# A change to a kernel

A Trainium2 kernel in raw Bass. Each change is traced through the code before it is run; then its result is given, and at the end why.

## The inputs

From the reference program:

~~~python
D_MODEL = 1024
BATCH = 1
SEQ = 512
DEPTH = 1
HEAD_DIM = 64
N_BRANCHES = 4
BRANCH_WIDTH = D_MODEL // 4
A_HEADS = BRANCH_WIDTH // HEAD_DIM
A_PATTERNS = ((128, 1), (512, 4), (2048, 16))
A_BLOCK = 128
B_HEADS = BRANCH_WIDTH // HEAD_DIM
B_LATENT = D_MODEL // 16
IDX_HEADS = 8
IDX_DIM = 32
TOPK_MAX = 256
TOPK_DIV = 4
Q_BLOCK = 128
C_HEADS = 4
C_KEY_DIM = 32
C_VAL_DIM = BRANCH_WIDTH // C_HEADS
C_GATE_RANK = 16
C_GATE_TAU = 16.0
C_CHUNK = 64
D_HEADS = 4
D_HEAD_SIZE = BRANCH_WIDTH // D_HEADS
D_DECAY_RANK = 16
D_ICLR_RANK = 16
D_GATE_RANK = 32
D_GN_EPS = 64e-5
D_IN_WIDTH = 3 * BRANCH_WIDTH + D_DECAY_RANK + D_ICLR_RANK + D_GATE_RANK
RPB_BUCKETS = 32
RPB_MAX_DIST = 2048
RPB_HEADS = A_HEADS + B_HEADS
MOE_GROUPS = 4
MOE_PER_GROUP = 8
MOE_EXPERTS = MOE_GROUPS * MOE_PER_GROUP
MOE_TOPK = 2
MOE_HIDDEN = 256
DN_ALPHA = (2 * DEPTH) ** 0.25
DN_BETA = (8 * DEPTH) ** -0.25
LN_EPS = 1e-5
IN_WIDTH = sum(w for _, w in IN_SPLITS)
DEPTH_2 = 2
GRID_W = 64
def setup_inputs(seed=0):
    out = dict(first_inputs(seed))
    for name, value in second_inputs(seed + 1).items():
        if name != "x":
            out[name + "_2"] = value
    return out
def setup_inputs(seed=0):
    import zlib
    import numpy as np
    out = dict(_drawn_inputs(seed))
    spreads = {}
    factors = {'b_kv_gain': 3.473,
     'c_norm_gain': 3.212,
     'd_w2': 3.517,
     'd_a0': 3.596,
     'd_k_k': 8.0,
     'd_k_a': 3.297,
     'd_gn_w': 4.162,
     'd_gn_b': 8.0,
     'router_g_bias': 6.278,
     'router_e_bias': 6.493,
     'norm_mem_g_2': 8.0,
     'ret_norm_g_2': 6.73,
     'pool_scale_2': 4.256,
     'na_q_norm_g_2': 8.0,
     'na_k_norm_g_2': 8.0,
     'na_rpb_2': 56.615,
     'mem_q_norm_g_2': 8.0,
     'mem_k_norm_g_2': 8.0,
     'norm_ffn_g_2': 2.965}
    for name, (base, spread) in spreads.items():
        noise = np.random.default_rng([zlib.crc32(name.encode()), seed]).standard_normal(out[name].shape)
        drawn = base * np.exp(spread * noise) if base else spread * noise
        out[name] = __import__('jax').numpy.asarray(drawn.astype(out[name].dtype))
    for name, factor in factors.items():
        out[name] = (out[name] * factor).astype(out[name].dtype)
    return out
~~~

## The kernel

This version passes the check below. Parts that the changes do not touch are left out, as marked.

~~~python
import math
from contextlib import ExitStack, contextmanager
import numpy as np
import concourse.bass as bass
from concourse import mybir
F32 = mybir.dt.float32
F32R = mybir.dt.float32r
ALU = mybir.AluOpType
ACT = mybir.ActivationFunctionType
AX = mybir.AxisListType
SEQ, D, FF, LAYERS, EXPERTS = 512, 1024, 2816, 2, 32
KT = D // 128
# ... lines 13 to 28 left out
_widths = dict(ident=128, ones=128, blk64=128, gla_mask=128, up_same=128, up_other=128, low_same=128, up=128,
# ... lines 30 to 35 left out
P1 = dict(ln_g=0, ln_b=16, kv_gain=32, a_bias=33, c_norm=34, mu=36, w0=43, a0=45, k_k=47, k_a=49, r_k=51, gn_w=53,
          gn_b=55)
P1_COLS = 57
P2 = dict(mix=0, mem=8, ffn=16, ret=24, pool=26, naq=28, nak=29, memq=30, memk=31, decay=32)
P2_COLS = 40
T1 = dict(aq=0, ak=2, bq=4, iq=6, ckv=8, ik=9, low=10, cq=11, ck=12, cg=13, dr=15, dk=17, dv=19)
T1_TILES = 21
T2 = dict(rq=0, rk=2, rg=4, pv=6, nq=8, nk=10, mq=12)
# ... lines 44 to 54 left out
class Stream:
# ... lines 56 to 86 left out
    def divide(self, pool):
        for c in range(self.n_split, self.to_split):
# ... lines 89 to 92 left out
            pool.tensor_tensor(self.hi[:, s, :], self.raw[:, s, :], self.zero[:, 0:1].to_broadcast([128, CHUNK]),
# ... lines 94 to 124 left out
def stage(k, *names, drained=False):
    nc = k.nc
    with ExitStack() as ctx:
        sems = [ctx.enter_context(nc.semaphore(n)) for n in names]
# ... lines 129 to 134 left out
def memory(k, **shapes):
    with ExitStack() as ctx:
        out = []
        for name, shape in shapes.items():
            dt = F32
            if shape[0] in ("r", "i"):
                dt, shape = (F32R if shape[0] == "r" else mybir.dt.int32), shape[1:]
            k.tensors += 1
            out.append(ctx.enter_context(k.nc.sbuf_tensor(f"{name}_{k.tensors}", [128, *shape], dt)))
        yield out[0] if len(out) == 1 else out
def const(k, name, rows=slice(0, 128)):
    return k.consts[rows, CONST[name]:CONST[name] + _widths[name]]
def split_start(k):
    names = ("zeroed", "consts_in", "x_in", "rounded_x", "split_x")
    def scalar(act, zeroed, consts_in, x_in, rounded_x, split_x):
        for t in range(KT):
            act.dma_start(k.res[:, t, :], k.dram["xT"][:, t, :]).then_inc(x_in, 16)
        act.dma_start(k.consts[:, :], k.dram["consts"]).then_inc(consts_in, 16)
        act.dma_start(k.par1[:, :], k.dram["params1"]).then_inc(consts_in, 16)
        act.dma_start(k.mats1[:, :], k.dram["mats1"]).then_inc(consts_in, 16)
        act.wait_ge(consts_in, 48)
    def gpsimd(pool, zeroed, *_):
        pool.wait_ge(zeroed, 1)
    def tensor(pe, t, zeroed, consts_in, x_in, rounded_x, split_x):
        pe.wait_ge(split_x, t + 1)
    def vector(dve, zeroed, consts_in, x_in, rounded_x, split_x):
        dve.memset(k.ws.zero[:, :], 0.0).then_inc(zeroed, 1)
        dve.memset(k.eps[:, 0:1], 1e-5).then_inc(zeroed, 1)
        dve.memset(k.eps[:, 1:2], 1e-6).then_inc(zeroed, 1)
        dve.memset(k.eps[:, 2:3], 64e-5).then_inc(zeroed, 1)
        dve.memset(k.eps[:, 3:4], 1.0).then_inc(zeroed, 1)
        dve.memset(k.eps[:, 4:5], 1e-5 / ALPHA ** 2).then_inc(zeroed, 1)
        for t in range(KT):
            if t == 0:
                dve.wait_ge(x_in, 16 * KT)
            dve.tensor_copy(k.xh[:, t, :], k.res[:, t, :]).then_inc(rounded_x, 1)
            dve.wait_ge(rounded_x, t + 1)
            dve.tensor_tensor(k.xl[:, t, :], k.res[:, t, :], k.xh[:, t, :].bitcast(F32), ALU.subtract).then_inc(
                split_x, 1)
    return names, dict(scalar=scalar, gpsimd=gpsimd, tensor=tensor, vector=vector)
def project(k, tiles, out, token_major, moving=None, n_moving=SEQ, first=None, aside=None):
    ws = k.ws
    moving = moving or (k.xh, k.xl)
    nt = n_moving // 128
    ws.plan(tiles * KT + sum(KT * w // 128 for _, w in token_major))
    first_names, first_run = first or ((), {})
    aside_names, aside_run = aside or ((), {})
    with stage(k, "product_ready", "product_copied", "rows_ready", "rows_copied", *first_names, *aside_names) as (
            block, product_ready, product_copied, rows_ready, rows_copied, *sems):
        first_sems, aside_sems = sems[:len(first_names)], sems[len(first_names):]
        @block.sync
        def _(sp):
            if "sync" in first_run:
                first_run["sync"](sp, *first_sems)
            if "loads" in aside_run:
                aside_run["loads"](sp, *aside_sems)
            ws.load(sp)
        @block.scalar
        def _(act):
            if "scalar" in first_run:
                first_run["scalar"](act, *first_sems)
            if "scalar" in aside_run:
                aside_run["scalar"](act, *aside_sems)
        @block.gpsimd
        def _(pool):
            if "gpsimd" in first_run:
                first_run["gpsimd"](pool, *first_sems)
            ws.divide(pool)
        @block.tensor
        def _(pe):
            if "tensor_start" in first_run:
                first_run["tensor_start"](pe, *first_sems)
            for j in range(tiles):
                if j >= 2:
                    pe.wait_ge(product_copied, j - 1)
                for t in range(KT):
                    if j == 0 and "tensor" in first_run:
                        first_run["tensor"](pe, t, *first_sems)
                    last = ws.product(pe, k.bank[j % 2][:, 0:n_moving],
                                      (moving[0][:, t, 0:n_moving], moving[1][:, t, 0:n_moving]), t == 0, t == KT - 1)
# ... lines 215 to 220 stand in the diff
                for t in range(KT):
                    still = [(moving[0][:, t, 128 * q:128 * q + 128], moving[1][:, t, 128 * q:128 * q + 128])
                             for q in range(nt)]
                    last = ws.product_tm(pe, [k.bank[4 + q][:, 0:width] for q in range(nt)], still, width // 128,
                                         t == 0, t == KT - 1)
                last.then_inc(rows_ready, 1)
        @block.vector
        def _(dve):
            if "vector" in first_run:
                first_run["vector"](dve, *first_sems)
            for j in range(tiles):
                dve.wait_ge(product_ready, j + 1)
                dve.tensor_copy(out[:, j, 0:n_moving], k.bank[j % 2][:, 0:n_moving]).then_inc(product_copied, 1)
                if j == tiles // 2 and "vector" in aside_run:
                    aside_run["vector"](dve, *aside_sems)
            for m, (rows, width) in enumerate(token_major):
                dve.wait_ge(rows_ready, m + 1)
                for q in range(nt):
                    last = dve.tensor_copy(rows[:, q, :], k.bank[4 + q][:, 0:width])
                last.then_inc(rows_copied, 1)
@contextmanager
def norm_buffers(k, n=SEQ, mean=False):
    with memory(k, nrm=((13 if mean else 4), n)) as b:
        yield b[:, 0:2, :], b[:, 0:3, :], b[:, 3, :], b[:, 4, :] if mean else None, b[:, 5:13, :] if mean else None
def norm_programs(k, src, gain, bias, eps, mean, buffers, hi=None, lo=None, out=None, n=SEQ, loads=()):
    ones = const(k, "ones")
    sq, y, rstd, mu, cent = buffers
    x = cent if mean else src
    names = ("summed", "mean_ready", "centred", "squared", "square_used", "log_ready", "rstd_ready", "norm_scaled",
             "norm_rounded", "tile_done", "norm_order", "loads_in")
    def sync(sp, summed, mean_ready, centred, squared, square_used, log_ready, rstd_ready, scaled,
             rounded, tile_done, order, loads_in):
        for dst, from_dram in loads:
            sp.dma_start(dst, from_dram).then_inc(loads_in, 16)
    def tensor_start(pe, summed, mean_ready, centred, squared, square_used, log_ready, rstd_ready, scaled,
                     rounded, tile_done, order, loads_in):
        if mean:
            for t in range(KT):
                last = pe.matmul(k.bank[0][:, 0:n], ones, src[:, t, :], start=t == 0, stop=t == KT - 1)
            last.then_inc(summed, 1)
        for t in range(KT):
            pe.wait_ge(squared, t + 1)
            pe.matmul(k.bank[1][:, 0:n], ones, sq[:, t % 2, :], start=t == 0, stop=t == KT - 1).then_inc(
                square_used, 1)
    def tensor(pe, t, summed, mean_ready, centred, squared, square_used, log_ready, rstd_ready, scaled,
               rounded, tile_done, order, loads_in):
        pe.wait_ge(tile_done, t + 1)
    def scalar(act, summed, mean_ready, centred, squared, square_used, log_ready, rstd_ready, scaled,
               rounded, tile_done, order, loads_in):
        for t in range(KT):
            if mean:
                act.wait_ge(centred, t + 1)
            if t >= 2:
                act.wait_ge(square_used, t - 1)
            act.activation(sq[:, t % 2, :], x[:, t, :], ACT.Square).then_inc(squared, 1)
        act.wait_ge(square_used, KT)
        act.activation(rstd, k.bank[1][:, 0:n], ACT.Ln, scale=1.0 / D, bias=eps).then_inc(log_ready, 1)
        act.wait_ge(log_ready, 1)
        act.activation(rstd, rstd, ACT.Exp, scale=-0.5).then_inc(rstd_ready, 1)
        if hi is not None:
            if loads:
                act.wait_ge(loads_in, 16 * len(loads))
            for t in range(KT):
                act.wait_ge(scaled, t + 1)
                act.activation(hi[:, t, :], y[:, t % 3, :], ACT.Identity, scale=gain(t),
                               bias=0.0 if bias is None else bias(t)).then_inc(rounded, 1)
    def vector(dve, summed, mean_ready, centred, squared, square_used, log_ready, rstd_ready, scaled,
               rounded, tile_done, order, loads_in):
        if mean:
            dve.wait_ge(summed, 1)
            dve.tensor_scalar(mu, k.bank[0][:, 0:n], 1.0 / D, None, ALU.mult).then_inc(mean_ready, 1)
            dve.wait_ge(mean_ready, 1)
            for t in range(KT):
                dve.tensor_tensor(cent[:, t, :], src[:, t, :], mu, ALU.subtract).then_inc(centred, 1)
        dve.wait_ge(rstd_ready, 1)
        if loads:
            dve.wait_ge(loads_in, 16 * len(loads))
        for i in range(KT + 1):
            if i < KT:
                if i >= 3:
                    dve.wait_ge(tile_done, i - 2)
                dve.tensor_tensor(y[:, i % 3, :], x[:, i, :], rstd, ALU.mult).then_inc(scaled, 1)
            t = i - 1
            if t < 0:
                continue
            dve.wait_ge(scaled, t + 1)
            if out is not None:
                last = dve.tensor_scalar(out[:, t, :], y[:, t % 3, :], gain(t), bias(t), ALU.mult, ALU.add)
                if hi is not None:
                    last.then_inc(order, 1)
                    dve.wait_ge(order, t + 1)
                    dve.wait_ge(rounded, t + 1)
                    last = dve.tensor_tensor(lo[:, t, :], out[:, t, :], hi[:, t, :].bitcast(F32), ALU.subtract)
            else:
                dve.wait_ge(rounded, t + 1)
                last = dve.scalar_tensor_tensor(lo[:, t, :], y[:, t % 3, :], gain(t), hi[:, t, :].bitcast(F32),
                                                ALU.mult, ALU.subtract)
            last.then_inc(tile_done, 1)
    return names, dict(sync=sync, tensor_start=tensor_start, tensor=tensor, scalar=scalar, vector=vector)
# ... lines 320 to 341 left out
def merge(k, scale_residual, x_dram=None):
    ws = k.ws
    with memory(k, yh=("r", KT, SEQ), yl=("r", KT, SEQ), mh=("r", KT, SEQ), ml=("r", KT, SEQ), sig=(2, SEQ),
# ... lines 345 to 428 left out
def attention(k, units, outs, strip_loads=(), strips_per=1):
# ... lines 430 to 436 left out
    with memory(k, att_p=(3, SEQ), att_t=(2, SEQ), att_s=(3, 4)) as (prob, probt, small), \
# ... lines 438 to 468 left out
                    last.then_inc(turned, 1)
                w = i - 3
                if w >= 0:
                    u = units[w]
                    pe.wait_ge(turned_copied, w + 1)
                    if u["pair"] >= 2:
                        pe.wait_ge(pair_copied, u["pair"] - 1)
                    nj = u["n"] // 128
                    for j in range(nj):
                        last = pe.matmul(pair_bank(u["pair"])[u["rows"], u["cols"]], u["values"][j],
                                         probt[:, w % 2, 128 * j:128 * j + 128], start=j == 0, stop=j == nj - 1)
                    last.then_inc(unit_done, 1)
        @block.scalar
        def _(act):
            for i in range(n_units + 2):
                if i < n_units:
                    u = units[i]
                    act.wait_ge(biased, i + 1)
                    act.activation(prob[:, i % 3, 0:u["n"]], prob[:, i % 3, 0:u["n"]], ACT.Exp,
                                   bias=small[:, i % 3, 0:1], accum_out=small[:, i % 3, 1:2]).then_inc(exp_ready, 1)
                v = i - 2
                if v >= 0:
                    n = units[v]["n"]
                    act.wait_ge(turned, v + 1)
                    if v >= 2:
                        act.wait_ge(unit_done, v - 1)
                    act.activation(probt[:, v % 2, 0:n], turn_bank(v)[:, 0:n], ACT.Copy).then_inc(turned_copied, 1)
        @block.vector
        def _(dve):
            step = Order(dve, order)
            waited = -1
            for i in range(n_units + 1):
                if i < n_units:
                    u = units[i]
                    p = prob[:, i % 3, 0:u["n"]]
                    dve.wait_ge(scores_ready, i + 1)
                    if i >= 3:
                        dve.wait_ge(turned, i - 2)
                    if u["strip"] is not None and u["strip"] != waited:
                        waited = u["strip"]
                        dve.wait_ge(strip_sem[waited % 2], 16 * (waited // 2 + 1))
                    s = score_bank(i)[:, 0:u["n"]]
                    if u["bias"] is None:
                        step(dve.tensor_scalar(p, s, u["scale"], None, ALU.mult))
                    else:
                        step(dve.scalar_tensor_tensor(p, s, u["scale"], u["bias"], ALU.mult, ALU.add))
                    if u["select"] is not None:
                        step(dve.tensor_tensor(p, p, u["select"], ALU.add))
                    dve.tensor_reduce(small[:, i % 3, 0:1], p, AX.X, ALU.max, negate=True).then_inc(biased, 1)
                v = i - 1
                if v >= 0:
                    b, n = v % 3, units[v]["n"]
                    dve.wait_ge(exp_ready, v + 1)
                    step(dve.reciprocal(small[:, b, 2:3], small[:, b, 1:2]))
                    dve.tensor_scalar(prob[:, b, 0:n], prob[:, b, 0:n], small[:, b, 2:3], None, ALU.mult).then_inc(
                        probs_ready, 1)
                    pair = units[v]["pair"]
                    if last_of_pair[pair] == v and pair >= 1:
                        dve.wait_ge(unit_done, last_of_pair[pair - 1] + 1)
                        dve.tensor_copy(outs[pair - 1], pair_bank(pair - 1)[:, :]).then_inc(pair_copied, 1)
            pair = units[-1]["pair"]
            dve.wait_ge(unit_done, n_units)
            dve.tensor_copy(outs[pair], pair_bank(pair)[:, :]).then_inc(pair_copied, 1)
def distance_bias(k, bias_dram, rows, tab, out):
    names = ("rows_in", "bias_ready", "bias_copied", "bias_stored")
    def loads(sp, rows_in, *_):
# ... lines 535 to 555 stand in the diff
    with memory(k, hn_sq=(2, SEQ), hn_r=(len(jobs), SEQ)) as (sq, r), \
            stage(k, "squared", "summed", "log_ready", "rstd_ready", "finished", "vector_order") as (
                block, squared, summed, log_ready, rstd_ready, finished, order):
        @block.tensor
        def _(pe):
            for i, n in enumerate(width):
                pe.wait_ge(squared, i + 1)
                pe.matmul(k.bank[i][:, 0:n], blk, sq[:, i % 2, 0:n], start=True, stop=True).then_inc(summed, 1)
        @block.scalar
        def _(act):
            for i, n in enumerate(width):
                if i >= 2:
                    act.wait_ge(summed, i - 1)
                act.activation(sq[:, i % 2, 0:n], jobs[i]["src"], ACT.Square).then_inc(squared, 1)
            for i, n in enumerate(width):
                act.wait_ge(summed, i + 1)
                act.activation(r[:, i, 0:n], k.bank[i][:, 0:n], ACT.Ln, scale=jobs[i]["scale"],
                               bias=jobs[i]["eps"]).then_inc(log_ready, 1)
            for i, n in enumerate(width):
                act.wait_ge(log_ready, i + 1)
                act.activation(r[:, i, 0:n], r[:, i, 0:n], ACT.Exp, scale=-0.5).then_inc(rstd_ready, 1)
        @block.vector
        def _(dve):
            step = Order(dve, order)
            for i, n in enumerate(width):
                dve.wait_ge(rstd_ready, i + 1)
                jobs[i]["finish"](dve, step, r[:, i, 0:n]).then_inc(finished, 1)
                dve.wait_ge(finished, i + 1)
def gained(src, gain):
    def finish(dve, step, rstd):
        step(dve.tensor_tensor(src, src, rstd, ALU.mult))
        return dve.tensor_scalar(src, src, gain, None, ALU.mult)
    return finish
def turn(k, jobs):
    with stage(k, "turned", "turned_copied") as (block, turned, turned_copied):
        @block.tensor
        def _(pe):
            for i, (_, srcs) in enumerate(jobs):
                if i >= 2:
                    pe.wait_ge(turned_copied, i - 1)
                for j, s in enumerate(srcs):
                    last = pe.transpose(k.bank[i % 2][:, 128 * j:128 * j + 128], s, const(k, "ident"))
                last.then_inc(turned, 1)
        @block.vector
        def _(dve):
            for i, (out, srcs) in enumerate(jobs):
                dve.wait_ge(turned, i + 1)
                dve.tensor_copy(out, k.bank[i % 2][:, 0:128 * len(srcs)]).then_inc(turned_copied, 1)
def select_keys(k, pj, lowt, select):
    heads, keep = 8, 128
    with memory(k, ix_rel=(4, SEQ), ix_score=(3, SEQ), ix_top=(3, 8)) as (rel, score, top), \
            stage(k, "score_ready", "rel_ready", "rel_used", "step_done") as (
                block, score_ready, rel_ready, rel_used, step_done):
        units = [(i, h) for h in range(heads) for i in (1, 2, 3)]
        @block.tensor
        def _(pe):
            for u, (i, h) in enumerate(units):
                if u >= 4:
                    pe.wait_ge(rel_ready, u - 3)
                rows = slice(32 * (h % 4), 32 * (h % 4) + 32)
# ... lines 616 to 628 left out
        def _(dve):
# ... lines 630 to 644 left out
            for n in range(2 * (keep // 8) + 3):
                for s, best, out in tiles:
                    if done >= 3:
                        dve.wait_ge(step_done, done - 2)
                    if n == 0:
                        last = dve.tensor_scalar(s, s, heads ** -0.5, None, ALU.mult)
# ... lines 651 to 661 left out
def mixers_ab(k, pj, av, bias_dram):
# ... lines 663 to 665 left out
    head_norm(k, [dict(src=kv, scale=1.0 / 64, eps=k.eps[:, 1:2], finish=gained(kv, g))])
    with memory(k, low_t=(4, 128), kv_t=(4, 128), strips=(2, STRIP)) as (lowt, kvt, strips):
# ... lines 668 to 672 left out
        units, loads = [], []
        for head in range(8):
            b, h = divmod(head, 4)
            rows = slice(64 * (h % 2), 64 * (h % 2) + 64)
            loads.append((strips[:, head % 2, :],
                          bass.AP(tensor=bias_dram.tensor, offset=128 * 1024 * head + 127,
                                  ap=[[1023, 128], [1, STRIP]])))
            for i in range(4):
# ... lines 681 to 688 left out
                units.append(dict(q=q, keys=keys, n=n, scale=0.125, strip=head, values=values, pair=2 * b + h // 2,
                                  bias=strips[:, head % 2, 384 - 128 * i:384 - 128 * i + n],
                                  select=select[:, i - 1, 0:n] if b and i else None, rows=rows, cols=tiles[i]))
        attention(k, units, [yb[:, 0, :], yb[:, 1, :], yb[:, 2, :], yb[:, 3, :]], strip_loads=loads)
# ... lines 693 to 712 left out
def mixer_c(k, pj, cv):
# ... lines 714 to 716 left out
    with memory(k, cum=(SEQ,), dec=(8,), e_tmp=(SEQ,), qd=(SEQ,), ki=(SEQ,), ku=(SEQ,), kut=(4, 128), att=(4, 4, 128),
                st=(8, 256)) as (cum, dec, tmp, qd, ki, ku, kut, att, st):
        with stage(k, "gate_ready", "abs_ready", "exp_ready", "log_ready", "cum_ready", "decays_ready",
# ... lines 720 to 738 left out
            def _(dve):
# ... lines 740 to 751 left out
                last = chunked(cum[:, :])[:, :, 63:64].to_broadcast([128, 8, 64])
# ... lines 753 to 761 left out
        with stage(k, "att_ready", "att_masked", "update_ready", "silu_ready", "states_ready", "out_ready",
# ... lines 763 to 796 left out
            def _(dve):
                step = Order(dve, order)
                heads = const(k, "gla_heads")
                for n in range(8):
                    dve.wait_ge(update_ready, 8)
                    upd = k.bank[update_bank(n)][:, update_cols(n)]
                    if n < 7:
                        step(dve.tensor_tensor(st[:, n + 1, :], upd, heads, ALU.mult))
# ... lines 805 to 807 left out
                mask = const(k, "gla_mask").rearrange("p (a t) -> p a t", a=1).to_broadcast([128, 4, 128])
# ... lines 809 to 821 left out
    head_norm(k, [dict(src=k.yb[:, 4 + p, :], scale=1.0 / 64, eps=k.eps[:, 1:2], finish=finish(p))
                  for p in range(2)])
def mixer_d(k, pj, av, cv):
# ... lines 825 to 838 left out
    with memory(k, tl=(SEQ,), zs=(2, 4)) as (tl, zs):
# ... lines 840 to 848 left out
        with stage(k, "inner_ready", "low_ready", "sigmoids_ready", "gates_copied", "vector_order") as (
                block, inner_ready, low_ready, sigmoids_ready, gates_copied, order):
            @block.scalar
            def _(act):
                act.activation(tl[0:16, :], low[0:16, :], ACT.Tanh).then_inc(inner_ready, 1)
                act.activation(tl[32:48, :], low[32:48, :], ACT.Copy).then_inc(inner_ready, 1)
# ... lines 855 to 882 left out
        with stage(k, "squared", "summed", "norm_ready", "exponent_ready", "exps_ready", "exps_used",
# ... lines 884 to 908 left out
            def _(dve):
# ... lines 910 to 918 left out
                for p in range(2):
# ... lines 920 to 924 left out
                    mid = tmp2[:, 0:4].rearrange("p (c t) -> p c t", t=1).to_broadcast([128, 4, 128])
# ... lines 926 to 968 left out
        head_norm(k, [dict(src=y[p], scale=1.0 / 64, eps=k.eps[:, 2:3], finish=finish(p)) for p in range(2)])
def delta_chunks(k, at, bt, kt, rt, vt, btt, ktt, zs, free):
    SETS, LAG = 15, 3
    four = lambda ap: ap.rearrange("p (h t) -> p h t", h=4)
    wide = lambda name, n: const(k, name).rearrange("p (a t) -> p a t", a=1).to_broadcast([128, n, 128])
    rows = [slice(64 * (h % 2), 64 * (h % 2) + 64) for h in range(4)]
# ... lines 975 to 981 left out
    before = lambda c, n: SETS * (c // 2) + n
    with memory(k, d_own=(9, SEQ), d_r=(2, 256), d_u=(2, 256), d_z=(2, 64)) as (own, rr_all, uu_all, z), \
# ... lines 984 to 987 left out
        for lane in range(2):
# ... lines 989 to 991 left out
            lanes.append(dict(ed=ed, el=el, md=md, nt=nt, bi=bi, ki=ki, s1=s1, s2=s2, s3=el, s4=md, s5=ed, pq=pq,
# ... lines 993 to 1156 left out
def moe(k, gain1, bias1, gain2, bias2):
# ... lines 1158 to 1168 left out
    with memory(k, raw=(3, CHUNK), work=(13 * SEQ,), gh=("r", 2, KT * ROWS), gl=("r", 2, KT * ROWS), xtm=(4, D),
# ... lines 1170 to 1368 left out
        def _(act):
            def rounds(c):
# ... lines 1371 to 1376 left out
                act.activation(g_hi[c % 4], g_raw[c % 4], ACT.Copy).then_inc(g_rounded, 1)
            def rows_back(n):
                act.wait_ge(rows_turned, n + 1)
                act.activation(xtm[:, n // 2, halves[n % 2]], k.bank[2 + n % 2][:, :], ACT.Copy).then_inc(rows_out, 1)
            def round_rows(b):
                for half in range(2):
# ... lines 1383 to 1385 left out
                    act.activation(gh[:, b % 2, halves[half]], k.bank[2 + half][:, :], ACT.Copy).then_inc(x_rounded, 1)
            def y_out_low(b):
# ... lines 1388 to 1390 left out
                act.activation(y_rows[b % 2][:, 0:SEQ], k.bank[4][:, :], ACT.Copy).then_inc(y_low, 1)
# ... lines 1392 to 1430 left out
        def _(dve):
# ... lines 1432 to 1435 left out
            bc = lambda ap, n: ap.to_broadcast([128, 4, n])
# ... lines 1437 to 1449 left out
            spread = pick[:, :, :].rearrange("p q (g a) -> p (q g) a", a=1).to_broadcast([128, 16, 8])
# ... lines 1451 to 1455 left out
            rank8 = const(k, "rank8").rearrange("p (a e) -> p a e", a=1).to_broadcast([128, 4, 32])
# ... lines 1457 to 1472 left out
            rk, ob, ex, turn, row, blk = (at[:, j, :] for j in range(6))
# ... lines 1474 to 1481 left out
            ends = upto.rearrange("p (b e) -> p b e", b=1).to_broadcast([128, OVERFLOW, 32])
            blocks = numbers[:, 0:OVERFLOW].rearrange("p (b e) -> p b e", e=1).to_broadcast([128, OVERFLOW, 32])
# ... lines 1484 to 1489 left out
            every = rank[:, :, :].rearrange("p (a q) e -> p a (q e)", a=1).to_broadcast([128, 2, 128])
# ... lines 1491 to 1493 left out
            for of, out in ((base, ob), (numbers[:, 0:32], ex)):
                step(dve.tensor_tensor(by_expert, by_pick,
                                       of.rearrange("p (a e) -> p a e", a=1).to_broadcast([128, 8, 32]), ALU.mult))
# ... lines 1497 to 1500 left out
            step(dve.scalar_tensor_tensor(row, turn, -float(ROWS), rk, ALU.mult, ALU.add))
# ... lines 1502 to 1505 left out
            spread8 = lambda ap, n: ap.rearrange("p (b e) -> p b e", e=1).to_broadcast([128, 8, n])
            first = lambda n: numbers[:, 0:n].rearrange("p (b e) -> p b e", b=1).to_broadcast([128, 8, n])
            dve.tensor_tensor(work[:, 3 * D:4 * D].rearrange("p (b e) -> p b e", e=128), first(128), spread8(row, 128),
# ... lines 1509 to 1566 left out
def retention(k, pj, rv):
    par = lambda n, j=0: k.par2[:, P2[n] + j:P2[n] + j + 1]
    rotate = const(k, "rotate")
    with memory(k, decays=(4, STRIP)) as decays:
        with memory(k, tabs=(2 * SEQ + 2 * STRIP,), rot_t=(SEQ,), lgam=(3, 8)) as (tabs, tmp, lgam):
# ... lines 1572 to 1617 left out
        with memory(k, wsc=(2, 4, SEQ)) as wsc:
# ... lines 1619 to 1664 left out
    head_norm(k, [dict(src=k.yb[:, p, :], scale=1.0 / 64, eps=k.eps[:, 1:2], finish=finish(p)) for p in range(2)])
def pooling(k, pj, loads):
    n = SEQ + 16
    with memory(k, padded=(2, n), sums=(2, n), share=(2, SEQ)) as (padded, sums, share):
        with stage(k, "counts_in", "loads_in", "vector_order") as (block, counts_in, loads_in, order):
            @block.sync
            def _(sp):
# ... lines 1672 to 1674 left out
                for dst, src in loads:
                    sp.dma_start(dst, src).then_inc(loads_in, 16)
                sp.wait_ge(loads_in, 16 * len(loads))
# ... lines 1678 to 1699 left out
def grid_bias(k, layer, bias_dram, tab, made):
    names = ("rows_in", "bias_ready", "bias_copied", "bias_stored")
    def loads(sp, rows_in, *_):
        sp.dma_start(made[64:96, :], k.dram["na_rows"]).then_inc(rows_in, 16)
        sp.dma_start(tab[64:96, :], k.dram["na_rpb"][layer, :, :]).then_inc(rows_in, 16)
    def scalar(act, rows_in, bias_ready, bias_copied, bias_stored):
        act.wait_ge(bias_copied, 8)
        act.dma_start(bias_dram, made[0:60, :]).then_inc(bias_stored, 16)
        act.wait_ge(bias_stored, 16)
    def tensor(pe, rows_in, bias_ready, bias_copied, bias_stored):
        pe.wait_ge(rows_in, 32)
        for j in range(8):
            if j >= 2:
                pe.wait_ge(bias_copied, j - 1)
            pe.matmul(k.bank[2 + j % 2][0:60, :], tab[64:96, :], made[64:96, 512 * j:512 * j + 512], start=True,
                      stop=True).then_inc(bias_ready, 1)
    def vector(dve, rows_in, bias_ready, bias_copied, bias_stored):
        for j in range(8):
            dve.wait_ge(bias_ready, j + 1)
            dve.tensor_copy(made[0:60, 512 * j:512 * j + 512], k.bank[2 + j % 2][0:60, :]).then_inc(bias_copied, 1)
    return names, dict(loads=loads, scalar=scalar, tensor=tensor, vector=vector)
def grid_bias_loads(bias, bias_dram):
    out = []
    for half in range(2):
        for h in range(4):
            src = bass.AP(tensor=bias_dram.tensor, offset=15 * 4096 * h, ap=[[64, 64], [4096, 15], [1, 64]])
            out.append((bias[64 * half:64 * half + 64, h, half:half + 15, :], src))
    return out
def layer(k, i, bias_dram):
    par = lambda n, j=0: k.par2[:, P2[n] + j:P2[n] + j + 1]
    eps = k.eps[:, 1:2]
    with memory(k, yb=(KT, SEQ)) as k.yb:
        with memory(k, pj2=(T2_TILES, SEQ), rv=(4, 256), nv=(4, 256), mk=(2, 256), mv=(2, 256)) as (
                pj, rv, nv, mk, mv):
            with memory(k, memt=(KT, 256)) as memt:
                with memory(k, tab=(60,), made=(4096,)) as (tab, made), norm_buffers(k) as buffers:
                    norm = norm_programs(k, k.res, lambda t: par("mix", t), None, eps, False, buffers, k.xh, k.xl,
                                         loads=[(k.par2[:, :], k.dram["params2"][i, :, :]),
                                                (k.mats2[:, :], k.dram["mats2"][i, :, :]),
                                                (memt[:, :, :], k.dram["memT"])])
                    project(k, T2_TILES, pj, [(rv, 256), (nv, 256)], first=norm,
                            aside=grid_bias(k, i, bias_dram, tab, made))
                with memory(k, memh=("r", KT, 256), meml=("r", KT, 256)) as (memh, meml), \
# ... lines 1743 to 1746 left out
            for name, gain in (("nq", "naq"), ("nk", "nak"), ("mq", "memq")):
                for p in range(2):
                    src = pj[:, T2[name] + p, :]
                    jobs.append(dict(src=src, scale=1.0 / 64, eps=eps, finish=gained(src, par(gain))))
            for p in range(2):
                jobs.append(dict(src=mk[:, p, :], scale=1.0 / 64, eps=eps, finish=gained(mk[:, p, :], par("memk"))))
            head_norm(k, jobs)
            retention(k, pj, rv)
            with memory(k, na_bias=(4, 16, 64)) as bias:
                pooling(k, pj, grid_bias_loads(bias, bias_dram))
                units = []
                for h in range(4):
                    rows = slice(64 * (h % 2), 64 * (h % 2) + 64)
                    for q in range(4):
                        cols = slice(128 * q, 128 * q + 128)
                        b = bias[:, h, 7 - 2 * q:15 - 2 * q, :].rearrange("p r c -> p (r c)")
                        units.append(dict(q=pj[rows, T2["nq"] + h // 2, cols], keys=pj[rows, T2["nk"] + h // 2, :],
                                          n=SEQ, scale=0.125, bias=b, select=None, strip=None, rows=rows, cols=cols,
                                          values=[nv[:, j, 64 * h:64 * h + 64] for j in range(4)], pair=h // 2))
                for h in range(4):
                    rows = slice(64 * (h % 2), 64 * (h % 2) + 64)
                    for q in range(4):
                        cols = slice(128 * q, 128 * q + 128)
                        units.append(dict(q=pj[rows, T2["mq"] + h // 2, cols], keys=mk[rows, h // 2, :], n=256,
# ... lines 1771 to 1775 left out
def feed_forward(k, gain, eps):
    ws = k.ws
    nf = FF // 128
    with memory(k, fh=("r", nf, SEQ), fl=("r", nf, SEQ), work=(3, SEQ)) as (fh, fl, work):
# ... lines 1780 to 1785 left out
            @block.sync
            def _(sp):
                ws.load(sp)
            @block.gpsimd
            def _(pool):
                ws.divide(pool)
            @block.tensor
            def _(pe):
                norm["tensor_start"](pe, *norm_sems)
                for j in range(nf):
                    if j >= 2:
                        pe.wait_ge(pair_read, j - 1)
                    for m, done in ((0, act_ready), (1, lin_ready)):
                        for t in range(KT):
                            if j == 0 and m == 0:
                                norm["tensor"](pe, t, *norm_sems)
                            last = ws.product(pe, k.bank[2 * (j % 2) + m][:, :], (k.xh[:, t, :], k.xl[:, t, :]),
                                              t == 0, t == KT - 1)
                        last.then_inc(done, 1)
            @block.scalar
            def _(act):
                norm["scalar"](act, *norm_sems)
                for j in range(nf):
                    act.wait_ge(act_ready, j + 1)
                    act.activation(silu[:, j % 2, :], k.bank[2 * (j % 2)][:, :], ACT.Silu).then_inc(silu_ready, 1)
            @block.vector
            def _(dve):
                norm["vector"](dve, *norm_sems)
                step = Order(dve, order)
                for j in range(nf):
                    dve.wait_ge(silu_ready, j + 1)
                    dve.wait_ge(lin_ready, j + 1)
                    dve.tensor_tensor(mid[:, 0, :], silu[:, j % 2, :], k.bank[2 * (j % 2) + 1][:, :],
                                      ALU.mult).then_inc(pair_read, 1)
                    dve.wait_ge(pair_read, j + 1)
                    step(dve.tensor_copy(fh[:, j, :], mid[:, 0, :]))
                    step(dve.tensor_tensor(fl[:, j, :], mid[:, 0, :], fh[:, j, :].bitcast(F32), ALU.subtract))
        add_product(k, nf, fh, fl, 1.0)
def store_out(k, c0):
    ws = k.ws
    end = c0 + LAYERS * LAYER_CHUNKS
    with stage(k, "stored") as (block, stored):
        @block.sync
        def _(sp):
            sp.dma_start(k.dram["outT"], k.res[:, :, :]).then_inc(stored, 16)
            sp.wait_ge(stored, 16)
            for c in (end + 1, end + 2):
                sp.wait_ge(ws.loaded[c % SLOTS], 16 * (c // SLOTS + 1))
def build(nc, dram):
    with ExitStack() as ctx:
        k = Kernel(nc, dram)
        k.bank = [ctx.enter_context(nc.psum_tensor(f"bank{b}", [128, 512], F32)) for b in range(8)]
        k.ws = Stream(nc, ctx, dram["weights"])
        k.ws.limit = FIRST_CHUNKS
        k.xh, k.xl, k.res, k.consts, k.par1, k.par2, k.mats1, k.mats2, k.eps = ctx.enter_context(memory(
            k, xh=("r", KT, SEQ), xl=("r", KT, SEQ), res=(KT, SEQ), consts=(CONSTS,), par1=(P1_COLS,),
            par2=(P2_COLS,), mats1=(548,), mats2=(256,), eps=(5,)))
        bias_dram = nc.dram_tensor("distance_bias", (8, 128, 1024), F32, kind="Internal").ap()
        k.rows_dram = nc.dram_tensor("token_rows", (SEQ, D), F32, kind="Internal").ap()
        k.picked_dram = nc.dram_tensor("picked_rows", (2 * SEQ, D), F32, kind="Internal").ap()
# ... lines 1846 to 1852 stand in the diff
                mixer_c(k, pj, cv)
                mixer_d(k, pj, av, cv)
            merge(k, ALPHA, k.dram["xT"])
        par = lambda n, j: k.par1[:, P1[n] + j:P1[n] + j + 1]
        moe(k, lambda t: par("ln_g", t), lambda t: par("ln_b", t), lambda t: par("ln_g", 8 + t),
            lambda t: par("ln_b", 8 + t))
        c0 = k.ws.blocks // 16
        with nc.Fori(0, LAYERS) as i:
            k.ws.turn = i * LAYER_CHUNKS
            layer(k, i, grid_dram)
            assert k.ws.blocks == 16 * (c0 + LAYER_CHUNKS)
        store_out(k, c0)
def fm_blocks(w):
    k, f = w.shape
    return w.reshape(k // 128, 128, f // 128, 128).transpose(2, 0, 1, 3).reshape(-1, 128, 128)
def tm_blocks(w):
    k, f = w.shape
    return w.reshape(k // 128, 128, f // 128, 128).transpose(0, 2, 1, 3).reshape(-1, 128, 128)
def merge_blocks(gate, branch):
    g = gate.reshape(8, 128, 4, 8, 128).transpose(3, 2, 0, 1, 4)
    b = branch.reshape(4, 2, 128, 8, 128).transpose(3, 0, 1, 2, 4)
    return np.concatenate([g, b], axis=2).reshape(-1, 128, 128)
def pair_blocks(a, b):
    x = fm_blocks(a).reshape(-1, 8, 128, 128)
    y = fm_blocks(b).reshape(-1, 8, 128, 128)
    return np.stack([x, y], axis=1).reshape(-1, 128, 128)
def weight_stream(v):
    w = v["w_in"][0]
    off = dict(aq=0, ak=256, av=512, bq=768, ckv=1024, iq=1088, ik=1344, iw=1376, cq=1384, ck=1512, cv=1640,
               ca=1896, cg=1912, dr=2168, dk=2424, dv=2680, dw=2936, da=2952, dg=2968, gate=3000)
    def cols(name, n):
        return w[:, off[name]:off[name] + n]
    low = np.zeros((D, 128), np.float32)
    low[:, 0:16] = cols("dw", 16)
    low[:, 32:48] = cols("da", 16)
    low[:, 64:96] = cols("dg", 32)
    low[:, 96:112] = cols("ca", 16)
    low[:, 112:120] = cols("iw", 8)
    fm = np.concatenate([cols("aq", 256), cols("ak", 256), cols("bq", 256), cols("iq", 256), cols("ckv", 64),
                         cols("ckv", 64)] + [cols("ik", 32)] * 4 + [low, cols("cq", 128), cols("ck", 128),
                         cols("cg", 256), cols("dr", 256), cols("dk", 256), cols("dv", 256)], axis=1)
    parts = [fm_blocks(fm), tm_blocks(cols("av", 256)), tm_blocks(cols("cv", 256)),
             merge_blocks(cols("gate", 4 * D), v["w_branch"][0]), fm_blocks(v["w_out"][0]),
             np.zeros((8, 128, 128), np.float32)]
    for e in range(EXPERTS):
        parts.append(tm_blocks(np.concatenate([v["moe_w_gate"][0, e], v["moe_w_up"][0, e]], axis=1)))
        parts.append(tm_blocks(v["moe_w_down"][0, e]))
    for l in range(LAYERS):
        w2 = v["w_in_2"][l]
        sec = [w2[:, 256 * n:256 * n + 256] for n in range(9)]
        rq, rk, rv, rg, pv, nq, nk, nv, mq = sec
        parts += [fm_blocks(np.concatenate([rq, rk, rg, pv, nq, nk, mq], axis=1)), tm_blocks(rv), tm_blocks(nv),
                  fm_blocks(v["w_mem_kv_2"][l][:, 0:256]), tm_blocks(v["w_mem_kv_2"][l][:, 256:512]),
                  merge_blocks(v["w_gate_2"][l], v["w_branch_2"][l]), fm_blocks(v["w_out_2"][l]),
                  pair_blocks(v["w_ffn_in_2"][l][:, 0:FF], v["w_ffn_in_2"][l][:, FF:2 * FF]),
                  fm_blocks(v["w_ffn_out_2"][l])]
    parts.append(np.zeros((16 * SPARE, 128, 128), np.float32))
    s = np.concatenate(parts, axis=0)
    assert s.shape[0] == 16 * (CHUNKS + SPARE)
    return np.ascontiguousarray(s.reshape(-1, 16, 128, 128).transpose(0, 2, 1, 3).reshape(-1, 128, CHUNK))
# ... lines 1913 to 1983 left out
def device_arrays(v):
# ... lines 1985 to 1993 left out
    tab = np.zeros((34, 8), f32)
    tab[0:32] = v["rpb_table"]
    tab[32, 0:4] = 1.0
    tab[33, 4:8] = 1.0
    a["rpb"] = tab
# ... lines 1999 to 2037 left out
def kernel(**inputs):
# ... lines 2039 to 2042 left out
    dram = {k: nc.dram_tensor(k, x.shape, F32, kind="ExternalInput").ap() for k, x in arrays.items()}
    dram["outT"] = nc.dram_tensor("outT", (128, 8, SEQ), F32, kind="ExternalOutput").ap()
# ... lines 2045 to 2048 left out
~~~

## The check

Each version is built for the chip and then run in the instruction-level simulator with its race detector on. The run must end, and the outputs must be finite and agree with the reference within bounds. A version can fail by a data race, a semaphore race, a deadlock, NaN or inf, wrong values, a read of memory that it has not written, or a refusal by the build. The simulator fills memory that was never written with NaN and refuses most reads of bytes that still belong to an earlier tile.

## Change 1, to the kernel above

~~~diff
--- before.py
+++ after.py
@@ -215,6 +215,8 @@
                 last.then_inc(product_ready, 1)
                 if j == tiles // 2 and "tensor" in aside_run:
                     aside_run["tensor"](pe, *aside_sems)
+                if 6 <= j < 14 and "tensor_heads" in aside_run:
+                    aside_run["tensor_heads"](pe, *aside_sems, heads=[j - 6])
             for m, (_, width) in enumerate(token_major):
                 if m:
                     pe.wait_ge(rows_copied, m)
@@ -535,21 +537,26 @@
         sp.dma_start(rows[0:34, :], k.dram["dist_rows"]).then_inc(rows_in, 16)
         sp.dma_start(tab[0:34, :], k.dram["rpb"]).then_inc(rows_in, 16)
     def scalar(act, rows_in, bias_ready, bias_copied, bias_stored):
-        act.wait_ge(bias_copied, 2)
         for h in range(8):
-            row = out[h:h + 1, :].rearrange("p (a x) -> p a x", a=1).to_broadcast([1, 128, 1024])
-            act.dma_start(bias_dram[h:h + 1, :, :], row).then_inc(bias_stored, 16)
+            for j in range(2):
+                act.wait_ge(bias_ready, 2 * h + j + 1)
+                if h >= 2 and j == 0:
+                    act.wait_ge(bias_stored, 16 * (h - 1))
+                act.activation(out[:, h % 2, 512 * j:512 * j + 512], k.bank[2 + j][:, :], ACT.Copy).then_inc(
+                    bias_copied, 1)
+            act.wait_ge(bias_copied, 2 * h + 2)
+            act.dma_start(bias_dram[h, :, :], out[:, h % 2, :]).then_inc(bias_stored, 16)
         act.wait_ge(bias_stored, 128)
-    def tensor(pe, rows_in, bias_ready, bias_copied, bias_stored):
-        pe.wait_ge(rows_in, 32)
-        for j in range(2):
-            pe.matmul(k.bank[2 + j][0:8, :], tab[0:34, :], rows[0:34, 512 * j:512 * j + 512], start=True,
-                      stop=True).then_inc(bias_ready, 1)
-    def vector(dve, rows_in, bias_ready, bias_copied, bias_stored):
-        for j in range(2):
-            dve.wait_ge(bias_ready, j + 1)
-            dve.tensor_copy(out[0:8, 512 * j:512 * j + 512], k.bank[2 + j][0:8, :]).then_inc(bias_copied, 1)
-    return names, dict(loads=loads, scalar=scalar, tensor=tensor, vector=vector)
+    def tensor(pe, rows_in, bias_ready, bias_copied, bias_stored, heads):
+        if 0 in heads:
+            pe.wait_ge(rows_in, 32)
+        for h in heads:
+            for j in range(2):
+                if h:
+                    pe.wait_ge(bias_copied, 2 * h - 1 + j)
+                pe.matmul(k.bank[2 + j][:, :], tab[0:34, h:h + 1].to_broadcast([34, 128]),
+                          rows[0:34, 512 * j:512 * j + 512], start=True, stop=True).then_inc(bias_ready, 1)
+    return names, dict(loads=loads, scalar=scalar, tensor_heads=tensor)
 def head_norm(k, jobs):
     blk = const(k, "blk64")
     width = [job["src"].shape[-1] for job in jobs]
@@ -1846,7 +1853,7 @@
         grid_dram = nc.dram_tensor("grid_bias", (60, 4096), F32, kind="Internal").ap()
         with memory(k, yb=(KT, SEQ)) as k.yb:
             with memory(k, pj=(T1_TILES, SEQ), av=(4, 256), cv=(4, 256)) as (pj, av, cv):
-                with memory(k, rows=(1024,), tab=(8,), bias_rows=(1024,)) as (rows, tab, bias_rows):
+                with memory(k, rows=(1024,), tab=(8,), bias_rows=(2, 1024)) as (rows, tab, bias_rows):
                     project(k, T1_TILES, pj, [(av, 256), (cv, 256)], first=split_start(k),
                             aside=distance_bias(k, bias_dram, rows, tab, bias_rows))
                 mixers_ab(k, pj, av, bias_dram)
~~~

### Trace

1. Hunks in order.
   - `project`, tensor program: for `6 <= j < 14` it calls `tensor_heads` with `heads=[j - 6]`.
   - `distance_bias`, `scalar`: copies PSUM banks 2 and 3 into `out[:, h % 2, ...]`, increments `bias_copied`, stores each head by DMA on `bias_stored`, and waits on `bias_stored` from h = 2.
   - `distance_bias`, `tensor`: one head at a time, 128-column broadcast weights, full banks 2 and 3.
   - `distance_bias`, `vector`: removed, and the returned dict changes.
   - `build`: `bias_rows` goes from (1024,) to (2, 1024), 4096 bytes more per partition.

2. Is every head issued, and once? `T1_TILES=21`, so j runs 0..20. j = 6 gives heads [0], j = 9 gives [3], j = 13 gives [7]. That is eight calls with two matmuls each, so `bias_ready` ends at 16. The semaphores go positionally and `heads` by keyword, which matches `def tensor(pe, rows_in, bias_ready, bias_copied, bias_stored, heads)`. `grid_bias` still returns `tensor` and `vector` and no `tensor_heads`, so its path is unchanged. The vector and old tensor calls are guarded by `in aside_run`. This closes.

3. Are the matmul operands legal? The stationary operand is `tab[0:34, h:h + 1].to_broadcast([34, 128])`: 34 partitions and 128 columns of step 0. The moving operand is `rows[0:34, 512 * j:...]`, 34 by 512. The output is [128, 512] F32, exactly one 2 KiB bank. Partitions come from dim 0, and the zero step is on a later dim, which is an ordinary element step. Both operands are F32. The output is `tab[:, h]` dotted with `rows`, repeated on all 128 partitions. The old code had the same row as `out[h]` and broadcast it in the DMA, so the values agree. `pe.wait_ge(rows_in, 32)` covers both loads, two increments of 16 waited at their total, before head 0; later heads follow it on the same queue.

4. PSUM reuse of banks 2 and 3. For (h, j) the PE waits `bias_copied >= 2h - 1 + j`. The last reader of that bank is copy (h-1, j), whose completion brings the count to 2(h-1) + j + 1 = 2h - 1 + j.
   - h = 1, j = 0: waits 1, copy (0,0).
   - h = 1, j = 1: waits 2, copy (0,1).
   - h = 4, j = 0: waits 7, copy (3,0), the seventh.
   - h = 7, j = 1: waits 14, copy (6,1), the fourteenth.
   
   The Trainium skill's TensorE page says the ScalarE queue is strict FIFO, and only ACT copies increment this semaphore. On the ACT side `act.wait_ge(bias_ready, 2 * h + j + 1)` gives 1, 2, ..., 16, one for each matmul, and matmuls complete in program order. While ACT reads bank 2, the PE may write bank 3 or banks 0/1, which are different banks. The row products use banks 4..7. No collision arises here.

5. Can the PE and ACT block each other? ACT first runs `split_start`'s scalar, whose wait is on DMAs it has itself issued. It then waits for `bias_ready` 1, which the PE gives at j = 6. The PE waits at j = 7 for copy (0,0), which needs nothing from later PE work. The ACT waits on `bias_stored` need only DMAs already issued. Product copies are on the vector engine, which no longer takes part in the bias. No cycle appears.

6. ACT copy to DMA: before `act.dma_start(bias_dram[h, :, :], out[:, h % 2, :])` stands `act.wait_ge(bias_copied, 2 * h + 2)`. h = 0 waits 2, h = 3 waits 8, h = 7 waits 16. Both halves are then in SBUF. Shapes are [128, 1024] on both sides, with HBM rows contiguous. Read before write is excluded.

7. Reuse of the `out` slots. For h = 2, `out[:, 0, :]` was read by store 0. The guard is `if h >= 2 and j == 0: act.wait_ge(bias_stored, 16 * (h - 1))`, so 16. Which increments can meet it? ACT's order up to there is: store 0 issued; copies (1,0) and (1,1); wait `bias_copied` 4; store 1 issued; wait `bias_ready` 5; wait `bias_stored` 16. Nothing between store 0 and store 1 waits for store 0 to finish. Both may be in flight, both on `bias_stored`.

8. Does issue order on ACT's queue rescue this? The Trainium skill's DMA page says completion is not FIFO per issuing engine, and that with two DMAs in flight on one semaphore, a wait for an intermediate total can pass before the earlier one has fully landed, since each engine posts its own +1. With 128 partitions each store runs on 16 engines. For instance, 12 engines of store 0 and 4 of store 1 give 16 while four engines of store 0 are still reading `out[:, 0, :]`. The wait at h = 2 can therefore be met by different increments. At h = 4 the wait is 48 with stores 0..3 issued, total 64, the same pattern with stores 2 and 3. At h = 7 it is 96 with 112 issued. Every wait from h = 2 to h = 7 is ambiguous in this way.

9. Does PE pacing order the stores? `bias_ready` for head 1 comes after tile j = 7, which takes a while, and store 0 may usually have landed by then. That is elapsed time; no semaphore makes store 1's issue depend on store 0's completion. The other printed multi-DMA waits are at full totals (`consts_in` 48, `x_in` 16 * KT), and `attention` splits its strips over `strip_sem[waited % 2]`, so none has this form. The suspicion stands.

10. The consequence beyond the semaphore: copy (2,0) may overwrite `out[:, 0, 0:512]` under store 0's read. That is a data hazard caused by the same wait. The final `act.wait_ge(bias_stored, 128)` is the exact total of eight stores and is sound, so the later strip loads from `bias_dram` are ordered.

11. Space: 4096 more bytes per partition live only while `project` runs, and are released before `mixers_ab`. The stream's size is among the lines left out, so no total can be formed; growth is small.

12. Weighing: the operands, PSUM handshake, counts and values all close. The fault is `act.wait_ge(bias_stored, 16 * (h - 1))` with two stores outstanding on one semaphore, first met at h = 2. The ambiguous wait comes before the copy that would make a data race, so the forecast is a semaphore race. The remaining doubt is whether the detector judges by possible order or by the order that occurs, given the spacing in time.

Verdict before the run: it fails with a semaphore race (chance of passing: 13 in 100).

### Result

The version failed with a semaphore race.

~~~text
SemaphoreRace: Activation (I-112) waits for semaphore $117 bias_stored >= 16, which can be met by Activation (I-103) (incremented it to 16) and also by Activation (I-109) (incremented it to 32): on hardware the wait may pass after either.
~~~

## Trying a fix

Steps 7 and 8 found this. At h = 2, `bias_stored >= 16` counts store 0 (I-103), while store 1 (I-109) is also in flight on that semaphore. Each store must be issued only after its predecessors' full total; one wait before the DMA supplies this and frees the slot.

~~~diff
--- before.py
+++ after.py
@@ -541,9 +541,9 @@
             for j in range(2):
                 act.wait_ge(bias_ready, 2 * h + j + 1)
-                if h >= 2 and j == 0:
-                    act.wait_ge(bias_stored, 16 * (h - 1))
                 act.activation(out[:, h % 2, 512 * j:512 * j + 512], k.bank[2 + j][:, :], ACT.Copy).then_inc(
                     bias_copied, 1)
             act.wait_ge(bias_copied, 2 * h + 2)
+            if h:
+                act.wait_ge(bias_stored, 16 * h)
             act.dma_start(bias_dram[h, :, :], out[:, h % 2, :]).then_inc(bias_stored, 16)
         act.wait_ge(bias_stored, 128)
~~~

Before store h exactly h stores have been issued, so 16 * h is their full total, and no other store can supply part of it. Store h - 2 is complete before store h - 1 is issued, hence before the copies of head h overwrite its slot. The last wait stays at 128. The new waits need only DMAs already issued, so no cycle arises. A later fault that the message hid, in the broadcast operand or the values, is the remaining risk. Chance of passing: 91 in 100.

The patched version passed the check.

The run confirms that exact totals before each store remove the race, and that nothing else fails in the simulator; the patched version was not run on a chip. The patch cures the fault but orders more than needed: stores no longer overlap each other, though a store can still overlap the next head's copies. "Each store must be issued only after its predecessors' full total" is too strong: one semaphore per slot would also identify the store.

## Why change 1 failed

The deciding rule is on the DMA page of the Trainium skill: completion is not FIFO per issuing engine, and two DMAs in flight on one semaphore can together meet a wait meant for the earlier one. Store 1's increments are ordered neither after the wait at head 2 nor after store 0's.

Before the change each head had its own row of `out`, written once and never reused, so only the exact closing total of 128 was waited.

A chip can be harmed by the same fault: head 2's copy may overwrite `out[:, 0, :]` while store 0 still reads it, which puts wrong bias values in DRAM (not run).

The trace in hindsight. The forecast was right. Steps 7 and 8 decided it, and both hold; the later totals, 48 of 64 at head 4 and 96 of 112 at head 7, recount correctly.

Step 11 rests on left-out lines for the space total; the build accepted the patched version with the same buffers. Step 12's doubt whether the detector judges by possible order is settled: the message says the wait "can be met by" either increment.

The pass of the patched version also agrees in the simulator with steps 2 to 6, whose lines it keeps apart from the wait on `bias_stored` inside the loop, which step 5 counts and the patch replaces.

To carry over. When DMA stores alternate between two buffers and count on one semaphore, list every store already issued at each reuse wait. If the wait's value is below their total, and a store beyond that value was issued without first waiting for the counted ones to complete, it does not identify the older store: either use one semaphore per slot, or wait for the full total before the next store is issued.
